# A change to a kernel

A Trainium2 kernel in raw Bass. Each change is traced through the code before it is run; then its result is given, and at the end why.

## The inputs

From the reference program:

~~~python
D_MODEL = 1024
BATCH = 1
SEQ = 512
DEPTH = 2
N_META = 16
CHUNK = 64
EPS = 1e-6
HG_HEADS = 4
HG_DIM = 128
HG_WIDTH = HG_HEADS * HG_DIM
RET_HEADS = 4
RET_DK = 32
RET_DV = 64
RET_QK_WIDTH = RET_HEADS * RET_DK
RET_V_WIDTH = RET_HEADS * RET_DV
ROPE_BASE = 10000.0
LRU_WIDTH = 256
LRU_BLOCKS = 4
LRU_BLOCK = LRU_WIDTH // LRU_BLOCKS
LRU_CONV = 4
LRU_C = 8.0
D_MIX = HG_WIDTH + RET_V_WIDTH + LRU_WIDTH
IN_SIZES = (HG_WIDTH, HG_WIDTH, HG_WIDTH, HG_WIDTH,
            RET_QK_WIDTH, RET_QK_WIDTH, RET_V_WIDTH, RET_V_WIDTH,
            LRU_WIDTH, LRU_WIDTH)
IN_COLS = sum(IN_SIZES)
IN_SPLITS = tuple(int(s) for s in np.cumsum(IN_SIZES)[:-1])
D_FF = 2816
FFN_CONV = 3
N_MIXERS = 2
N_ATTN_LAYERS = (DEPTH + 1) // 2
N_GMLP_LAYERS = DEPTH // 2
DIFF_HEADS = 8
DIFF_HEAD_DIM = D_MODEL // DIFF_HEADS // 2
DIFF_V_DIM = 2 * DIFF_HEAD_DIM
DIFF_QK_WIDTH = DIFF_HEADS * 2 * DIFF_HEAD_DIM
DIFF_V_WIDTH = DIFF_HEADS * DIFF_V_DIM
Q_BLOCK = 128
GMLP_GROUPS = 8
def setup_inputs(seed=0):
    out = dict(first_inputs(seed))
    for name, value in second_inputs(seed + 1).items():
        if name != "x":
            out[name + "_2"] = value
    return out
def setup_inputs(seed=0):
    import zlib
    import numpy as np
    out = dict(_drawn_inputs(seed))
    spreads = {}
    factors = {'lru_gate_a_b': 6.231, 'lru_gate_i_b': 4.59}
    for name, (base, spread) in spreads.items():
        noise = np.random.default_rng([zlib.crc32(name.encode()), seed]).standard_normal(out[name].shape)
        drawn = base * np.exp(spread * noise) if base else spread * noise
        out[name] = __import__('jax').numpy.asarray(drawn.astype(out[name].dtype))
    for name, factor in factors.items():
        out[name] = (out[name] * factor).astype(out[name].dtype)
    return out
~~~

## The kernel

This version passes the check below. Parts that the changes do not touch are left out, as marked.

~~~python
from contextlib import ExitStack
import numpy as np
import concourse.bass as bass
from concourse import mybir
F32 = mybir.dt.float32
F32R = mybir.dt.float32r
ALU = mybir.AluOpType
ACT = mybir.ActivationFunctionType
AX = mybir.AxisListType
ds = bass.ds
P = 128
D = 1024
KD = D // P
META, SEQ = 16, 512
T1 = META + SEQ
# ... lines 16 to 18 left out
NF = DFF // P
HF = NF // 2
EPS, LN_EPS = 1e-6, 1e-5
# ... lines 22 to 26 left out
HH, RH, RDK, RDV = 4, 4, 32, 64
# ... lines 28 to 30 left out
NG = GH // P
# ... lines 32 to 40 left out
def param_rows():
    rows = []
# ... lines 43 to 58 left out
ROWS = param_rows()
HALF_ROWS = 4
COL = {key: n for n, key in enumerate(ROWS)}
NROW_TILES = -(-len(ROWS) // P)
SQUARES = ["identity", "mean1024", "mean128", "mean64", "rotate", "causal", "future", "one"]
def constants():
# ... lines 65 to 81 left out
    squares = np.concatenate([sq[n] for n in SQUARES], 1).astype(f)
    masks = []
    for (_, n), levels in zip((CHUNKS[0], CHUNKS[1]), (LEVELS[0], MERGED)):
        parts = [np.eye(P)[:, :n]]
# ... lines 86 to 102 left out
    for sign, scale in ((1, 1.0), (-1, RDK ** -0.5)):
# ... lines 104 to 137 left out
    assert done == len(steps)
    return at
# ... lines 140 to 145 stand in the diff
    def __init__(self, name, slabs, kc, source, base, cols=P, half=0):
        self.name, self.slabs, self.kc, self.source, self.base = name, slabs, kc, source, base
        self.cols, self.half = cols, half
class Signal:
    def __init__(self, sem, events):
        self.sem = sem
        self.place = {e: n + 1 for n, e in enumerate(events)}
# ... lines 153 to 160 left out
def build(nc, a, out, upto=99):
    ctx = ExitStack()
    with ctx:
        def sb(name, cols, dt=F32):
            return ctx.enter_context(nc.sbuf_tensor(name, [P, cols], dt))
        def sem(name):
            return ctx.enter_context(nc.semaphore(name))
        h = sb("h", KD * T1)
        xhigh = sb("xhigh", KD * T1, F32R)
        xlow = sb("xlow", KD * T1, F32R)
        KC = HF
        raw = sb("raw", 2 * KC * P)
        whigh = sb("whigh", 2 * KC * P, F32R)
        wlow = sb("wlow", 2 * KC * P, F32R)
        fresh = sb("fresh", 2 * T1)
        sqr = sb("sqr", 2 * T1)
        acc = sb("acc", T1)
        rstd = sb("rstd", T1)
        par = sb("par", NROW_TILES * P)
        small = sb("small", 64)
        rcol = sb("rcol", 24)
        rcol2 = sb("rcol2", 24)
        squares = sb("squares_sb", len(SQUARES) * P)
# ... lines 184 to 186 left out
        def square(name, rows=P, cols=P):
            k = SQUARES.index(name) * P
            return squares[0:rows, k:k + cols]
        def blocks(T):
            m = T - T2
            return [(0, 0, m)] * (m > 0) + [(t, t, P) for t in range(m, T, P)]
# ... lines 193 to 195 left out
        class Region:
            def __init__(self, tag, start=0):
                self.tag, self.at = tag, start
            def sb(self, name, cols, dt=F32):
                t = nc.alloc_sbuf_tensor_at(f"{self.tag}_{name}", [P, cols], dt, offset=a0 + self.at)
                self.at += -(-cols * 4 // 32) * 32
                assert self.at <= left * 4, (self.tag, name, self.at, left * 4)
                return t
# ... lines 204 to 207 left out
        gatew = rt.sb("gatew", 8 * P)
        rg = Region("load")
# ... lines 210 to 215 stand in the diff
        q = rg.sb("q", HH * T1)
        v_at = rg.at
# ... lines 218 to 223 left out
        logf = rg.sb("logf", HH * T1)
        kk = rg.sb("kk", HH * T1)
        ro = rg.sb("ro", 2 * T1)
# ... lines 227 to 241 left out
        rg = Region("mixv", v_at)
# ... lines 243 to 245 left out
        rg = Region("mixr", ret_gate_at)
        rq = rg.sb("rq", T1)
        rk = rg.sb("rk", T1)
        rg = Region("mixa", lru_gate_at)
        la = rg.sb("la", 2 * T1)
        rg = Region("mixh")
        cv = rg.sb("cv", 2 * T1)
        li = rg.sb("li", 2 * T1)
        rg = Region("mixl", lev_at)
# ... lines 255 to 260 left out
        rg = Region("mixo", logf_at)
# ... lines 262 to 264 left out
        rg = Region("ffn")
# ... lines 266 to 275 left out
        rg = Region("att")
# ... lines 277 to 294 left out
        rg = Region("gm")
        vtok2 = rg.sb("vtok2", NG * T2)
        assert rg.at <= 2 * KD * T1 * 4
        rg = Region("gmo", 2 * KD * T1 * 4)
# ... lines 299 to 308 left out
        rg = Region("gmw", uu_at)
        wraw = rg.sb("wraw", 8 * P)
        bs = rg.sb("bs", 8 * P)
        rg = Region("store")
        otok = rg.sb("otok", KD * T2)
        big = ctx.enter_context(nc.psum_tensor("big", [P, 2048], F32))
        misc = ctx.enter_context(nc.psum_tensor("misc", [P, 2048], F32))
        BANK = 512
        stages = []
        def stage(name, slabs, kc, source, cols=P):
# ... lines 319 to 379 left out
        stages = [s for s in stages if s in used]
        n_slabs = stages[-1].base + stages[-1].slabs
        kc_of = [s.kc for s in stages for _ in range(s.slabs)]
        norm_of, tile_of, fill_of, unfresh, gain_of, x_of = {}, {}, {}, {}, {}, {}
# ... lines 384 to 418 left out
        for n, ph in enumerate(plan):
            if ph[0] in ("cffn", "ffn"):
                FFN_AT[n] = NF * len(FFN_AT)
# ... lines 422 to 427 stand in the diff
        h_loaded = sem("h_loaded")
# ... lines 429 to 431 left out
        slab_done, first_half = sem("slab_done"), sem("first_half")
        tile_out = [sem(f"tile_out{n}") for n in range(2)]
        squared, summed = sem("squared"), sem("summed")
        ms_done, rstd_ready = sem("ms_done"), sem("rstd_ready")
        rstd_spread, rstd_wide = sem("rstd_spread"), sem("rstd_wide")
        fresh_ready, xhigh_ready, x_ready = sem("fresh_ready"), sem("xhigh_ready"), sem("x_ready")
# ... lines 438 to 524 left out
        def hc(k, T=T1):
# ... lines 526 to 535 left out
        def wide(ps, slot, T):
            at0 = slot * 1024 + (BANK - parts(T)[0][1] if T > T2 else 0)
            return ps[:, at0:at0 + T]
        def parts(T):
            first = T // 2 + T // 2 % 2
            return [(0, first), (first, T - first)] if T > T2 else [(0, T)]
        def kept(n):
            return T1 if n < 3 else T2
        S_LB, S_OML, S_OMLS, S_SP, S_NSP, S_GQ, S_SUB, S_NLAM, S_TMP, S_FG = 0, 8, 16, 24, 28, 32, 33, 34, 36, 56
# ... lines 545 to 550 stand in the diff
        def next_of(n):
            m = n + 1
# ... lines 553 to 555 left out
        def load_slab(eng, st, s, i, n):
            if not isinstance(n, int) or n >= 2:
                eng.wait_ge(slab_split, n - 1)
            dst = raw[:, s * KC * P:s * KC * P + st.kc * P].rearrange("p (k c) -> p k c", c=st.cols)
            eng.dma_start(dst, st.source[s](i)).then_inc(raw_in[s], 16)
        par_loads = []
        n = 0
        while n < len(ROWS):
# ... lines 564 to 577 left out
            while k < m:
                e = min(m, (k // P + 1) * P)
                par_loads.append((rowt[k % P:k % P + e - k, k // P * P:(k // P + 1) * P], flat[k - n:e - n, :]))
# ... lines 581 to 583 left out
        @block.sync
        def _(eng):
# ... lines 586 to 591 stand in the diff
            eng.dma_start(level_masks[:, :], a["level_masks"]).then_inc(tab_in, 16)
            for k, name in enumerate(("attn_lambda_q1_2", "attn_lambda_k1_2", "attn_lambda_q2_2", "attn_lambda_k2_2")):
                eng.dma_start(lamv[:, k * AD:(k + 1) * AD], a[name][0].partition_broadcast(P)).then_inc(lam_in, 16)
            for st in stages:
                def pair(i, st=st):
# ... lines 597 to 603 stand in the diff
                            for half in range(2):
                                c0 = (l * 2 + g) * 2 * P
# ... lines 606 to 609 left out
                    repeat(eng, 1, st.slabs // 2, pair)
# ... lines 611 to 618 left out
        def _(eng):
            eng.memset(gatew[:, :], 0.0).then_inc(gate_zero, 1)
            for dst, src in par_loads[2::3]:
                eng.dma_start(dst, src).then_inc(par_in_soft, 16)
            for st in stages:
                def pair(i, st=st):
                    for s in range(2):
                        at0, n = s * KC * P, st.kc * P
                        eng.wait_ge(high_rounded, st.base + 2 * i + s + 1)
                        eng.tensor_tensor(wlow[:, at0:at0 + n], raw[:, at0:at0 + n],
                                          whigh[:, at0:at0 + n].bitcast(F32), ALU.subtract).then_inc(slab_split, 1)
                if st.name == "gv":
                    pair(0)
                    eng.wait_ge(slab_done, st.base)
# ... lines 633 to 640 left out
        def _(eng):
            def high_part(st, s, i):
# ... lines 643 to 645 left out
                if not isinstance(n, int) or n >= 2:
                    eng.wait_ge(slab_done, n - 1)
                eng.copy(whigh[:, at0:at0 + w], raw[:, at0:at0 + w]).then_inc(high_rounded, 1)
            def high_of(n):
                if n < n_slabs:
                    st = [s for s in stages if s.base <= n < s.base + s.slabs][0]
                    high_part(st, (n - st.base) % 2, (n - st.base) // 2)
            def slab_loop(st, body):
                last = st.slabs // 2 - 1
# ... lines 655 to 666 stand in the diff
                eng.wait_ge(fresh_ready, q + 1 - unfresh[n])
# ... lines 668 to 682 stand in the diff
                if m is None:
                    return
                T = norm_T[norm_of[m]]
                final = plan[m - 1][0] == "final"
                eng.wait_ge(tile_out[s], tiles_done)
                squares_free(norm_of[m], k)
# ... lines 689 to 711 left out
            def ffn(n, ph):
                T, drop = norm_T[norm_of[n]], norm_T[norm_of[n]] - kept(n)
                j0 = FFN_AT[n]
                for half in range(2):
# ... lines 716 to 718 left out
                    def body(i, ahead):
# ... lines 720 to 722 left out
                        if ph[0] == "cffn":
# ... lines 724 to 727 left out
                            eng.activation(zg[:, drop:T], wide(big, 0, T)[:, drop:T], ACT.Identity, bias=pdyn("ffn_conv_b", l, f),
                                           scale=pdyn("ffn_conv_w", l, 2 * 2 * NF + f)).then_inc(z_ready, 1)
# ... lines 730 to 733 left out
                            eng.activation(zu[:, drop:T], wide(big, 1, T)[:, drop:T], ACT.Identity,
                                           bias=pdyn("ffn_conv_b", l, NF + f),
                                           scale=pdyn("ffn_conv_w", l, 2 * 2 * NF + NF + f)).then_inc(z_ready, 1)
# ... lines 737 to 754 left out
            def mix(n, ph):
                l, first, outa, outb = ph[1], ph[2], ph[3], ph[4]
                s0, t0, q0 = first.base, tile_of[n], fill_of[n]
# ... lines 758 to 815 left out
                def out_copy(u):
# ... lines 817 to 822 left out
                    for n, i in enumerate(heads):
                        spare = junk[0:w, (n - 2) * P:(n - 1) * P] if n >= 2 else                             psel[0:w, 256 * (u % 2) + n * P:256 * (u % 2) + (n + 1) * P]
                        ins = eng.activation(spare, o[0:w, i * P:(i + 1) * P], ACT.Square,
                                             scale=float(P) ** -0.5,
                                             accum_out=osum[0:w, 4 * (c % 2) + i:4 * (c % 2) + i + 1])
                    ins.then_inc(osq_ready.sem, 1)
                def out_scale(c):
# ... lines 830 to 832 left out
                    for i in range(HH):
                        ins = eng.activation(o[0:w, i * P:(i + 1) * P], o[0:w, i * P:(i + 1) * P], ACT.Identity,
                                             scale=rcol[0:w, 20 + i:21 + i])
# ... lines 836 to 839 left out
                def out_place(c):
# ... lines 841 to 843 left out
                    eng.activation(by_chunk(q, c), src, ACT.Identity, scale=pcol("hg_norm_g", l)).then_inc(o_placed.sem, 1)
# ... lines 845 to 854 left out
                def ret_copy(c):
# ... lines 856 to 858 left out
                    eng.copy(ro[:, :].rearrange("p (i t) -> p i t", i=2)[:, :, tk:tk + w],
                             misc[:, at0:at0 + 2 * P].rearrange("p (i t) -> p i t", i=2)[:, :, 0:w]).then_inc(ro_ready.sem, 1)
                for i in range(6):
                    if i == 5:
                        eng.wait_ge(rvturned.sem, rvturned.at(l))
                        eng.copy(rvtok[0:META, 0:256], misc[0:META, 0:256])
# ... lines 865 to 873 stand in the diff
                eng.copy(rktok[0:META, 0:P], misc[0:META, 1280:1280 + P])
# ... lines 875 to 885 left out
                for p in range(2):
                    eng.wait_ge(gsig.sem, gsig.at(l, 1, "i"))
                    eng.activation(c1(la, p), c1(lr, p), ACT.Exp, scale=sm(S_NSP + 2 * l + p))
                    eng.activation(c1(lr, p), c1(lr, p), ACT.Tanh, scale=sm(S_SP + 2 * l + p)).then_inc(lru_exp.sem, 1)
# ... lines 890 to 904 left out
                for p in range(2):
                    eng.wait_ge(rcentred.sem, rcentred.at(l, p))
                    eng.activation(c1(rsqr, p), c1(ro, p), ACT.Square).then_inc(rsq.sem, 1)
# ... lines 908 to 915 left out
                def operand_high(j):
                    eng.wait_ge(rgated.sem if j < 2 else lgated.sem, rgated.at(l, j) if j < 2 else lgated.at(l, j - 2))
                    eng.copy(c1(xhigh, 4 + j), c1(ro, j) if j < 2 else c1(lh, j - 2)).then_inc(xhigh_ready, 1)
                for u in range(LAST):
# ... lines 920 to 923 left out
                    else:
                        eng.wait_ge(slab_done, s0 + MIX_TILES)
# ... lines 926 to 961 left out
            def attn(n, ph):
                first, outa, outb = ph[2], ph[3], ph[4]
                s0, t0, q0 = first.base, tile_of[n], fill_of[n]
# ... lines 965 to 981 left out
                def exps(i):
# ... lines 983 to 987 left out
                    for y, b in enumerate(bs):
                        L = (b + 1) * P
                        for c in range(2):
# ... lines 991 to 993 left out
                            ins = eng.activation(ex[:, lo:lo + L], misc[:, c * BANK + at0:c * BANK + at0 + L], ACT.Exp,
                                                 bias=top[:, k:k + 1], scale=alpha[:, ca:ca + 1],
                                                 accum_out=den[:, k:k + 1])
# ... lines 997 to 1043 left out
            def gmlp(n, ph):
# ... lines 1045 to 1051 left out
                def value_copy(m):
                    eng.wait_ge(g_turned, m + 1)
                    for j in range(4):
                        ins = eng.activation(vtok2[:, j * GH + m * P:j * GH + (m + 1) * P],
                                             misc[:, (m % 2) * BANK + j * P:(m % 2) * BANK + (j + 1) * P], ACT.Identity,
                                             accum_out=vsum[:, j * NG + m:j * NG + m + 1])
                    ins.then_inc(g_tok, 1)
                def variance(half, j):
# ... lines 1060 to 1063 left out
                    eng.activation(sqr[:, 0:1024], vtok2[:, at0:at0 + 1024], ACT.Square, scale=float(GH) ** -0.5,
                                   bias=shift[:, 4 * half + j:4 * half + j + 1],
                                   accum_out=var2[:, 4 * half + j:4 * half + j + 1]).then_inc(g_var, 1)
# ... lines 1067 to 1124 left out
        def _(eng):
            step = [0]
            def link(ins):
                step[0] += 1
                ins.then_inc(small_step, 1)
                eng.wait_ge(small_step, step[0])
            def small_parameters(part):
# ... lines 1132 to 1160 left out
                if part == 2:
# ... lines 1162 to 1183 left out
                    assert step[0] == SMALL_AT[2], step[0]
                if part == 3:
                    eng.wait_ge(small_act, 3)
                    fg, f1 = (par[:, COL[key]:COL[key] + KD] for key in (("final_norm_g", None, 0), ("ffn1_norm_2", 0, 0)))
                    link(eng.tensor_tensor(sm(S_FG, KD), fg, f1, ALU.mult))
# ... lines 1189 to 1201 stand in the diff
                t = tmp[:, 0:dst.shape[-1]]
                at = ((0 if ahead is None else ahead) + roots[0]) * ROOT_STEPS
                bits = dst.bitcast(mybir.dt.int32)
                def step(m, ins):
                    ins.then_inc(root_step, 1)
                    eng.wait_ge(root_step, at + m + 1)
                step(0, eng.tensor_scalar(dst, src, eps, None, ALU.add))
                step(1, eng.tensor_scalar(bits, bits, -0.5, float(ROOT_BITS), ALU.mult, ALU.add))
                step(2, eng.scalar_tensor_tensor(out=t, in0=src, scalar=eps, in1=dst, op0=ALU.add, op1=ALU.mult))
                step(3, eng.tensor_tensor(t, t, dst, ALU.mult))
                step(4, eng.scalar_tensor_tensor(out=t, in0=t, scalar=ROOT_P, in1=t, op0=ALU.add, op1=ALU.mult))
                step(5, eng.scalar_tensor_tensor(out=dst, in0=t, scalar=ROOT_Q, in1=dst, op0=ALU.add, op1=ALU.mult))
                step(6, eng.scalar_tensor_tensor(out=t, in0=src, scalar=eps, in1=dst, op0=ALU.add, op1=ALU.mult))
                step(7, eng.scalar_tensor_tensor(out=t, in0=t, scalar=-0.5, in1=dst, op0=ALU.mult, op1=ALU.mult))
                eng.scalar_tensor_tensor(out=dst, in0=t, scalar=1.5, in1=dst, op0=ALU.add, op1=ALU.mult
                                         ).then_inc(done, 1)
                if ahead is None:
                    roots[0] += 1
            def give(q, write):
                if q >= 2:
                    eng.wait_ge(x_ready, q - 1)
                write(q % 2).then_inc(fresh_ready, 1)
            def split_low(q, high, low):
                eng.wait_ge(xhigh_ready, q + 1)
# ... lines 1226 to 1233 stand in the diff
            def low_of(n, k, T):
                xh, xl = x_of[n]
                eng.wait_ge(xhigh_ready, fill_of[n] + k + 1)
                eng.scalar_tensor_tensor(out=c1(xl, k, T), in0=hc(k, T), scalar=gain(n, k),
                                         in1=c1(xh, k, T).bitcast(F32), op0=ALU.mult, op1=ALU.subtract
                                         ).then_inc(x_ready, 1)
            def final_root(j):
                step = [0]
                def chain(ins):
# ... lines 1243 to 1249 stand in the diff
                chain(eng.tensor_tensor(rcol2[:, 12:16], rcol2[:, 8:12], misc[:, 4:8], ALU.mult))
                root(rcol[:, 4:8], rcol2[:, 12:16], EPS, final_r, rcol2)
                eng.wait_ge(final_r, 2)
                eng.tensor_tensor(rcol[:, 8:12], rcol[:, 0:4], rcol[:, 4:8], ALU.mult).then_inc(rstd_ready, 1)
# ... lines 1254 to 1271 stand in the diff
                halves_done(st, s, i)
                eng.tensor_tensor(hc(2 * i + s, T), wide(big, s, T), hc(2 * i + s, T), ALU.add
# ... lines 1274 to 1277 left out
            def residual(st, n, tile0, T, scale=None, bias=None, per_tile=1, last=True, late=0):
# ... lines 1279 to 1286 left out
                def body(i):
                    for s in range(2):
# ... lines 1289 to 1291 left out
                        else:
                            eng.wait_ge(slab_done, st.base + per_tile * (k + 1) + (late if isinstance(k, int) and k == 0 else 0))
                        ps = wide(big, s, T)
                        if bias:
                            ins = eng.scalar_tensor_tensor(out=hc(k, T), in0=ps, scalar=bias(k), in1=hc(k, T),
                                                           op0=ALU.add, op1=ALU.add)
                        elif scale:
                            ins = eng.scalar_tensor_tensor(out=hc(k, T), in0=ps, scalar=scale, in1=hc(k, T),
                                                           op0=ALU.mult, op1=ALU.add)
                        else:
                            ins = eng.tensor_tensor(hc(k, T), ps, hc(k, T), ALU.add)
# ... lines 1303 to 1372 left out
            def mix(n, ph):
                l, first, outa, outb = ph[1], ph[2], ph[3], ph[4]
                s0, t0, q0 = first.base, tile_of[n], fill_of[n]
# ... lines 1376 to 1378 left out
                def scale(i):
                    eng.wait_ge(slab_done, s0 + i + 1)
                    dst = None
                    for lo, t, m in ((TILE_RQ, rq, 1), (TILE_RK, rk, 1), (TILE_RV, rv, 2), (TILE_HF, kk, 4),
                                     (TILE_HQ, q, 4), (TILE_HI, v, 4), (TILE_RG, ret_gate, 2),
                                     (TILE_LY, lru_gate, 2), (TILE_HG, hg_gate, 4)):
                        if lo <= i < lo + m:
                            dst = c1(t, i - lo)
                    if dst is None:
                        c = i - TILE_LX
                        dst = lx[:, c * XP + TAPS - 1:(c + 1) * XP]
                    eng.tensor_tensor(dst, wide(big, i % 2, T1), rstd[:, 0:T1], ALU.mult).then_inc(tile_out[i % 2], 1)
# ... lines 1391 to 1413 left out
                def product(u, j):
# ... lines 1415 to 1432 left out
                    for half, src in ((0, kk), (1, q))[r == 1:]:
                        ins = eng.tensor_tensor(dst[:, :, :, half, :], cut(src, r)[:, :, :, half, :],
# ... lines 1435 to 1447 left out
                def select(u):
# ... lines 1449 to 1452 left out
                    step = P if c == 0 else BANK
# ... lines 1454 to 1470 left out
                def carry(u):
# ... lines 1472 to 1477 left out
                    for n, i in enumerate(heads):
                        s_i = state[:, i * P:(i + 1) * P]
                        ins = eng.scalar_tensor_tensor(
# ... lines 1481 to 1504 left out
                def rope(x):
# ... lines 1506 to 1510 left out
                    eng.tensor_tensor(rtmp[:, 0:T1], wide(misc, x, T1), sin, ALU.mult).then_inc(rope_step.sem, 1)
# ... lines 1512 to 1562 left out
                def ret_carry(c):
# ... lines 1564 to 1566 left out
                        eng.tensor_copy(rstate[:, :], u).then_inc(rstate_ready.sem, 1)
                    else:
# ... lines 1569 to 1577 stand in the diff
                ret_query(0)
                scale(4)
                conv(0)
                scale(5)
                conv(1)
                scale(6)
                scale(7)
# ... lines 1585 to 1612 left out
                for p in range(2):
                    eng.wait_ge(rmean.sem, rmean.at(l, p))
                    eng.tensor_tensor(c1(ro, p), c1(ro, p), wide(misc, p, T1), ALU.subtract).then_inc(rcentred.sem, 1)
# ... lines 1616 to 1620 left out
                root(rcol[:, 0:20], misc[:, 0:20], EPS, rrstd.sem, rcol2)
# ... lines 1622 to 1631 left out
                def operand_low(j):
                    eng.wait_ge(xhigh_ready, qo + j + 1)
                    eng.tensor_tensor(c1(xlow, 4 + j), c1(ro, j) if j < 2 else c1(lh, j - 2),
                                      c1(xhigh, 4 + j).bitcast(F32), ALU.subtract).then_inc(x_ready, 1)
                for u in range(LAST):
# ... lines 1637 to 1645 left out
                    if u == 6:
                        eng.wait_ge(gates_ready.sem, gates_ready.at(l, "ret"))
                        for p in range(2):
                            eng.wait_ge(rnormed.sem, rnormed.at(l, p))
                            eng.tensor_tensor(c1(ro, p), c1(ro, p), c1(ret_gate, p), ALU.mult).then_inc(rgated.sem, 1)
# ... lines 1651 to 1673 left out
            def attn(n, ph):
                first, outa, outb = ph[2], ph[3], ph[4]
# ... lines 1676 to 1682 stand in the diff
                        eng.tensor_copy(arep[:, 8 * x:8 * x + 8].rearrange("p (j c) -> p j c", c=2),
                                        arow[:, :].unsqueeze(2).to_broadcast([P, 4, 2])).then_inc(arep_step, 1)
# ... lines 1685 to 1723 left out
                def combine(i):
# ... lines 1725 to 1744 left out
                    for y, (lo, L) in enumerate(spans):
                        A = c2(aa, sl, L, lo)
                        eng.wait_ge(astep, base + 3 + y)
                        ins = eng.scalar_tensor_tensor(out=A, in0=ex[:, sl * 1024 + lo:sl * 1024 + lo + L],
# ... lines 1749 to 1787 left out
            def gmlp(n, ph):
                sv, su, sa, sb2, sc = ph[2:]
                t0, q0 = tile_of[n], fill_of[n]
# ... lines 1791 to 1897 left out
        def _(eng):
            ident = square("identity")
            def slab(s, kc, xh, xl, T, slot, x0=0, width=T1, start=True, stop=True, before=None):
# ... lines 1901 to 1910 left out
                mm.then_inc(slab_done, 1)
            def slab_ready(n):
                eng.wait_ge(slab_split, n + 1)
# ... lines 1914 to 1922 left out
            def first_pair(st, tile0, T, q0, width=T1, X=None, n=None, spread=True):
                xh, xl = X or (xhigh, xlow)
                for step in range(KD + LAG):
                    if step in (0, LAG):
                        slab_ready(st.base + step // LAG)
                        slot_free(step // LAG, tile0 // 2)
                    if n is not None and step == MEANS_AT:
                        norm_means(n)
                    if n is not None and spread and step == SPREAD_AT:
                        norm_spread(n)
                    if step < KD:
                        eng.wait_ge(x_ready, q0 + step + 1)
                    for s, k in ((0, step), (1, step - LAG)):
                        if not 0 <= k < KD:
                            continue
                        for y, (w, x) in enumerate(((whigh, xh), (whigh, xl), (wlow, xh))):
                            for c, cn in parts(T):
                                mm = eng.matmul(wide(big, s, T)[:, c:c + cn],
                                                w[:, (s * KC + k) * P:(s * KC + k + 1) * P],
                                                x[:, k * width + c:k * width + c + cn],
                                                start=k == 0 and y == 0, stop=k == KD - 1 and y == 2)
                        if k == KD - 1:
                            mm.then_inc(slab_done, 1)
            def operand(q0):
                return lambda k: eng.wait_ge(x_ready, q0 + k + 1)
# ... lines 1948 to 1952 left out
            def row_spread(dst, slot, col, T, heads=1):
                for j, (_, lo, w) in enumerate(blocks(T)):
                    at0 = slot * 1024 + (BANK + T2 - T if T > T2 else 0)
                    for i in range(heads):
                        r = P // heads
                        c = col + j * heads + i
                        mm = eng.matmul(dst[i * r:(i + 1) * r, at0 + lo:at0 + lo + w],
                                        rcol[:, c:c + 1].to_broadcast([P, r]), square("identity", P, w),
                                        start=True, stop=True)
                return mm
# ... lines 1963 to 1969 stand in the diff
                    mm = column_means(misc, 4, "mean1024", acc2, T)
                mm.then_inc(ms_done, 1)
            def norm_spread(n):
                j = norm_of[n]
                T = norm_T[j]
                eng.wait_ge(rstd_ready, wide_of[j] + 1)
                mm = row_spread(misc, 0, 0, T)
                if plan[n - 1][0] == "final":
                    mm = row_spread(misc, 1, 8, T)
                mm.then_inc(rstd_spread, 1)
            def spread(dst, mat, src, T):
# ... lines 1981 to 2008 stand in the diff
                    eng.wait_ge(store_copied, k - 1)
                for j in range(4):
                    mm = eng.transpose(misc[:, (k % 2) * BANK + j * P:(k % 2) * BANK + (j + 1) * P],
                                       h[:, k * T1 + META + j * P:k * T1 + META + (j + 1) * P], ident)
                mm.then_inc(store_turned, 1)
            def ffn(n, ph):
                T, K = norm_T[norm_of[n]], kept(n)
# ... lines 2016 to 2038 left out
            def mix(n, ph):
                l, first, outa, outb = ph[1], ph[2], ph[3], ph[4]
                s0, t0, q0 = first.base, tile_of[n], fill_of[n]
                def tile_wait(i):
                    eng.wait_ge(tile_out[i % 2], (t0 + i) // 2 + 1)
# ... lines 2044 to 2122 left out
                def out_turn(c):
# ... lines 2124 to 2127 left out
                    for i in range(HH):
                        src = htok[c % 2][0:w, i * P:(i + 1) * P]
                        dst = misc[:, BANK + i * P:BANK + i * P + w]
                        mm = eng.transpose(dst, src, ident) if w == P else eng.matmul(
# ... lines 2132 to 2137 stand in the diff
                def ret_values():
                    for p in range(2):
                        tile_wait(TILE_RV + p)
                    eng.wait_ge(rope_step.sem, rope_step.at(l, "k", 0))
                    for c, (tk, w) in enumerate(CHUNKS):
# ... lines 2143 to 2157 left out
                def lru_gates(p):
# ... lines 2159 to 2162 left out
                    for x in range(2):
# ... lines 2164 to 2166 left out
                        spread(wide(misc, x, T1), gatew[:, w0:w0 + P], c1(cv, p), T1).then_inc(gated.sem, 1)
# ... lines 2168 to 2177 left out
                def ret_apply(c):
# ... lines 2179 to 2192 left out
                                        rp[0:w, i * w:(i + 1) * w], start=c == 0, stop=True)
                    if c < len(CHUNKS) - 1:
# ... lines 2195 to 2201 stand in the diff
                tile(4)
# ... lines 2203 to 2220 left out
                for p in range(2):
                    spread(wide(misc, p, T1), square("mean64"), c1(ro, p), T1).then_inc(rmean.sem, 1)
# ... lines 2223 to 2229 left out
                for p in range(2):
                    row_spread(misc, p, 10 * p, T1, heads=2).then_inc(rspread.sem, 1)
# ... lines 2232 to 2279 left out
            def attn(n, ph):
                first, outa, outb = ph[2], ph[3], ph[4]
                s0, t0, q0 = first.base, tile_of[n], fill_of[n]
# ... lines 2283 to 2500 left out
~~~

## The check

Each version is built for the chip and then run in the instruction-level simulator with its race detector on. The run must end, and the outputs must be finite and agree with the reference within bounds. A version can fail by a data race, a semaphore race, a deadlock, NaN or inf, wrong values, a read of memory that it has not written, or a refusal by the build. The simulator fills memory that was never written with NaN and refuses most reads of bytes that still belong to an earlier tile. The race detector takes semaphore waits and drains, with what follows from them, as order. Queue order serves between TensorE's matmuls and transposes, except in the row-tile case below; on another engine it does not order a compute instruction's write after an earlier compute instruction's read, whatever the distance. It also counts as data races, when nothing orders them, two engines on one PSUM bank and 32-partition quadrant, reads included; two matmuls from different row tiles of one tiling mode into one bank and quadrant; and two Pool instructions in which different Q7 cores both read or both write the same 16 partitions, the cores being counted from each operand's start partition. A wait on an engine's compute instruction covers its earlier compute instructions. Most reads of SBUF or PSUM bytes last written under another tensor's name are refused, padding included.

## Change 1, to the kernel above

~~~diff
--- before.py
+++ after.py
@@ -140,6 +140,7 @@
 EARLY_AT = early_steps()
 EARLY_DONE = {(j, s): h for h, steps in EARLY_AT.items() for x, j, s, k in steps if x == 0 and k == EARLY - 1}
 LAG = 4
+AHEAD = 5
 MEANS_AT, SPREAD_AT = 6, 8
 SMALL_AT = (3, 16, 38)
 class Stage:
@@ -210,6 +211,7 @@
         rowt = rg.sb("rowt", NROW_TILES * P)
         xin = rg.sb("xin", 5 * D)
         lamv = rg.sb("lamv", 4 * AD)
+        gfirst = rg.sb("gfirst", KD)
         rg = Region("mix")
         XP = T1 + TAPS - 1
         hg_gate = rg.sb("hg_gate", HH * T1)
@@ -422,6 +424,8 @@
         x_in = [sem(f"x_in{n}") for n in range(5)]
         par_in, tab_in, gatew_in, lam_in, ws_in = [sem(n) for n in ("par_in", "tab_in", "gatew_in", "lam_in", "ws_in")]
         gate_zero, squares_in, par_in_soft = sem("gate_zero"), sem("squares_in"), sem("par_in_soft")
+        ident_in, gfirst_in, gfirst_turned = sem("ident_in"), sem("gfirst_in"), sem("gfirst_turned")
+        gfirst_ready, rows_zero, rows_squared = sem("gfirst_ready"), sem("rows_zero"), sem("rows_squared")
         x_turned, par_turned = sem("x_turned"), sem("par_turned")
         par_ready, small_step = sem("par_ready"), sem("small_step")
         small_act = sem("small_act")
@@ -545,6 +549,8 @@
         def sm(c, n=1):
             return small[:, c:c + n]
         def gain(n, k):
+            if n == 0:
+                return gfirst[:, k:k + 1]
             if plan[n - 1][0] == "final":
                 return small[:, ds(S_FG + k, 1)]
             return pdyn(*gain_of[n], k)
@@ -586,6 +592,9 @@
             eng.dma_start(xin[0:META, 0:D], a["meta_tokens"]).then_inc(x_in[0], 16)
             for j in range(4):
                 eng.dma_start(xin[:, (j + 1) * D:(j + 2) * D], a["x"][0, P * j:P * j + P, :]).then_inc(x_in[j + 1], 16)
+            for s in range(2):
+                load_slab(eng, stages[0], s, 0, s)
+            eng.dma_start(squares[:, P:], a["squares"][:, P:]).then_inc(squares_in, 16)
             for dst, src in par_loads[1::3]:
                 eng.dma_start(dst, src).then_inc(par_in, 16)
             eng.dma_start(rotary[:, :], a["rotary"]).then_inc(tab_in, 16)
@@ -597,7 +606,6 @@
                     for s in range(2):
                         load_slab(eng, st, s, i, st.base + 2 * i + s)
                 if st.base == 0:
-                    pair(0)
                     eng.wait_ge(gate_zero, 1)
                     for l in L2:
                         for g, name in enumerate(("lru_gate_a_w", "lru_gate_i_w")):
@@ -655,12 +663,13 @@
                 body(0, lambda s: high_part(st, s, 1))
                 repeat(eng, 1, last, lambda i: body(i, lambda s: high_part(st, s, i + 1)))
                 body(last, lambda s: high_of(st.base + 2 * last + s + 2))
-            eng.dma_start(squares[:, :], a["squares"]).then_inc(squares_in, 16)
-            for dst, src in par_loads[0::3]:
+            eng.dma_start(squares[:, 0:P], a["squares"][:, 0:P]).then_inc(ident_in, 16)
+            eng.dma_start(*par_loads[0]).then_inc(gfirst_in, 16)
+            for dst, src in par_loads[3::3]:
                 eng.dma_start(dst, src).then_inc(par_in, 16)
             def squares_free(j, k):
                 if not isinstance(k, int) or k >= 2:
-                    eng.wait_ge(summed, 9 * j + k)
+                    eng.wait_ge(summed, 9 * (j - 1) + k)
             def squares_of(j, k, s, T):
                 eng.activation(c1(sqr, s, T), hc(k, T), ACT.Square).then_inc(squared, 1)
             def split_fresh(n, q, dst):
@@ -668,15 +677,18 @@
                 n = dst.shape[-1]
                 eng.copy(dst, c1(fresh, q % 2, n)).then_inc(xhigh_ready, 1)
             SMALL_EXPS = ((S_TMP, S_TMP, 8), (S_TMP + 8, S_TMP + 8, 4), (S_TMP + 12, S_TMP + 12, 2))
+            eng.wait_ge(rows_zero, 1)
+            for j in range(5):
+                eng.wait_ge(x_in[j], 16)
+                rows = P if j else META
+                eng.activation(sqr[0:rows, 0:D], xin[0:rows, j * D:(j + 1) * D], ACT.Square, scale=float(D) ** -0.5,
+                               accum_out=rcol[0:rows, 8 + j:9 + j]).then_inc(rows_squared, 1)
+            high_of(0)
+            eng.wait_ge(gfirst_ready, 1)
             for k in range(KD):
+                if k == 2:
+                    high_of(1)
                 eng.wait_ge(h_loaded, k + 1)
-                squares_free(0, k)
-                squares_of(0, k, k % 2, T1)
-            high_of(0)
-            eng.wait_ge(par_ready, NROW_TILES)
-            for k in range(KD):
-                if k == KD // 2:
-                    high_of(1)
                 eng.activation(c1(xhigh, k), hc(k), ACT.Identity, scale=gain(0, k)).then_inc(xhigh_ready, 1)
             def after_residual(n, k, s, tiles_done):
                 m = next_of(n)
@@ -865,9 +877,9 @@
                         eng.copy(rvtok[:, 256:1280], misc[:, 256:1280]).then_inc(rvtok_ready.sem, 1)
                         conv_start(0)
                     ahead(i)
-                    if n == 0 and i < len(SMALL_EXPS):
-                        src, dst, cols = SMALL_EXPS[i]
-                        eng.wait_ge(small_step, SMALL_AT[i])
+                    if n == 0 and 1 <= i <= len(SMALL_EXPS):
+                        src, dst, cols = SMALL_EXPS[i - 1]
+                        eng.wait_ge(small_step, SMALL_AT[i - 1])
                         eng.activation(sm(dst, cols), sm(src, cols), ACT.Exp).then_inc(small_act, 1)
                 conv_start(1)
                 eng.wait_ge(rkturned.sem, rkturned.at(l))
@@ -1189,13 +1201,13 @@
                     link(eng.tensor_tensor(sm(S_NLAM), sm(S_TMP + 13), sm(S_TMP + 12), ALU.subtract))
                     link(eng.tensor_scalar(sm(S_NLAM), sm(S_NLAM), LAM_INIT, None, ALU.subtract))
             def clear_sum(j, T):
-                if j:
-                    eng.wait_ge(ms_done, j)
+                if j > 1:
+                    eng.wait_ge(ms_done, j - 1)
                     eng.wait_ge(root_step, roots[0] * ROOT_STEPS)
                 eng.memset(acc[:, 0:T], 0.0).then_inc(summed, 1)
             def add_squares(j, k, s, T):
-                eng.wait_ge(squared, 8 * j + k + 1)
-                eng.wait_ge(summed, 9 * j + 1 + k)
+                eng.wait_ge(squared, 8 * (j - 1) + k + 1)
+                eng.wait_ge(summed, 9 * (j - 1) + 1 + k)
                 eng.tensor_tensor(acc[:, 0:T], acc[:, 0:T], c1(sqr, s, T), ALU.add).then_inc(summed, 1)
             roots = [0]
             def root(dst, src, eps, done, tmp=acc, ahead=None):
@@ -1226,8 +1238,12 @@
                 n = high.shape[-1]
                 eng.tensor_tensor(low, c1(fresh, q % 2, n), high.bitcast(F32), ALU.subtract).then_inc(x_ready, 1)
             def norm_root(j, T):
-                eng.wait_ge(ms_done, j + 1)
-                root(rcol[:, 0:len(blocks(T))], misc[:, 0:len(blocks(T))], EPS, rstd_ready, rcol2)
+                if j:
+                    eng.wait_ge(ms_done, j)
+                    root(rcol[:, 0:len(blocks(T))], misc[:, 0:len(blocks(T))], EPS, rstd_ready, rcol2)
+                else:
+                    eng.wait_ge(rows_squared, 5)
+                    root(rcol[:, 0:5], rcol[:, 8:13], EPS, rstd_ready, rcol2)
                 eng.wait_ge(rstd_spread, wide_of[j] + 1)
                 eng.tensor_copy(rstd[:, 0:T], by_block(misc, 0, T)).then_inc(rstd_wide, 1)
                 eng.wait_ge(rstd_wide, wide_of[j] + 1)
@@ -1243,7 +1259,7 @@
                     step[0] += 1
                     ins.then_inc(final_step, 1)
                     eng.wait_ge(final_step, step[0])
-                eng.wait_ge(ms_done, j + 1)
+                eng.wait_ge(ms_done, j)
                 root(rcol[:, 0:4], misc[:, 0:4], EPS, final_r, rcol2)
                 eng.wait_ge(final_r, 1)
                 chain(eng.tensor_tensor(rcol2[:, 8:12], rcol[:, 0:4], rcol[:, 0:4], ALU.mult))
@@ -1254,18 +1270,21 @@
                 eng.wait_ge(rstd_spread, wide_of[j] + 1)
                 eng.tensor_copy(rstd[:, 0:T2], by_block(misc, 1, T2)).then_inc(rstd_wide, 1)
                 eng.wait_ge(rstd_wide, wide_of[j] + 1)
-            clear_sum(0, T1)
+            eng.memset(rcol[:, 8:13], 0.0).then_inc(rows_zero, 1)
+            eng.wait_ge(gfirst_turned, 1)
+            eng.tensor_copy(gfirst[:, :], misc[:, 0:KD]).then_inc(gfirst_ready, 1)
+            eng.wait_ge(gfirst_ready, 1)
             for k in range(KD):
                 eng.wait_ge(x_turned, k + 1)
                 eng.tensor_copy(hc(k), misc[:, (k % 2) * 1024 + 496:(k % 2) * 1024 + 1024]).then_inc(h_loaded, 1)
-            for k in range(KD):
-                add_squares(0, k, k % 2, T1)
-            eng.wait_ge(par_turned, NROW_TILES)
-            for n in range(NROW_TILES):
-                eng.tensor_copy(par[:, n * P:(n + 1) * P], misc[:, n * P:(n + 1) * P]).then_inc(par_ready, 1)
-            eng.wait_ge(par_ready, NROW_TILES)
-            for k in range(KD):
-                low_of(0, k, T1)
+                if k:
+                    low_of(0, k - 1, T1)
+            low_of(0, KD - 1, T1)
+            def parameters():
+                eng.wait_ge(par_turned, NROW_TILES)
+                for n in range(NROW_TILES):
+                    eng.tensor_copy(par[:, n * P:(n + 1) * P], misc[:, n * P:(n + 1) * P]).then_inc(par_ready, 1)
+                eng.wait_ge(par_ready, NROW_TILES)
             def halves_done(st, s, i):
                 eng.wait_ge(slab_done if s else first_half, (st.base if s else st.half) + i + 1)
             def partial_tile(st, T, i, s):
@@ -1569,9 +1588,12 @@
                         eng.wait_ge(rstate_ready.sem, rstate_ready.at(l, c - 1))
                         eng.tensor_tensor(rstate[:, :], u, rstate[:, :], ALU.add).then_inc(rstate_ready.sem, 1)
                 for i in range(4):
-                    if n == 0:
+                    scale(i)
+                    if n == 0 and i == 1:
+                        parameters()
+                        small_parameters(0)
+                    if n == 0 and i:
                         small_parameters(i)
-                    scale(i)
                 eng.memset(lx[:, :].rearrange("p (c t) -> p c t", c=2)[:, :, 0:TAPS - 1], 0.0).then_inc(pad_zero.sem, 1)
                 rope(0)
                 rope(1)
@@ -1676,7 +1698,7 @@
                 s0, t0, q0 = first.base, tile_of[n], fill_of[n]
                 SX, VX = 3 * BANK, big[:, 3 * BANK:4 * BANK]
                 def row_root():
-                    eng.wait_ge(ms_done, norm_of[n] + 1)
+                    eng.wait_ge(ms_done, norm_of[n])
                     root(arow[:, :], misc[:, 0:4], EPS, arow_ready, rcol2)
                     eng.wait_ge(arow_ready, 1)
                     for x in range(2):
@@ -1963,7 +1985,7 @@
             def norm_means(n):
                 j = norm_of[n]
                 T = norm_T[j]
-                eng.wait_ge(summed, 9 * (j + 1))
+                eng.wait_ge(summed, 9 * j)
                 mm = column_means(misc, 0, "mean1024", acc, T)
                 if plan[n - 1][0] == "final":
                     eng.wait_ge(summed2, 9)
@@ -1981,28 +2003,59 @@
                 for c, n in parts(T):
                     mm = eng.matmul(dst[:, c:c + n], mat, src[:, c:c + n], start=True, stop=True)
                 return mm
-            eng.wait_ge(squares_in, 16)
+            eng.wait_ge(ident_in, 16)
+            eng.wait_ge(gfirst_in, 16)
+            eng.matmul(misc[:, 0:KD], rowt[0:KD, 0:P], square("identity", KD, KD), start=True, stop=True
+                       ).then_inc(gfirst_turned, 1)
             for j in range(5):
                 eng.wait_ge(x_in[j], 16)
-            for k in range(KD):
+            def x_turn(k):
                 at0 = (k % 2) * 1024 + 496
                 if k >= 2:
                     eng.wait_ge(h_loaded, k - 1)
+                if k == 0:
+                    eng.wait_ge(gfirst_ready, 1)
                 eng.matmul(misc[:, at0:at0 + META], xin[0:META, k * P:(k + 1) * P], square("identity", META, META),
                            start=True, stop=True)
                 for j in range(4):
                     mm = eng.transpose(misc[:, at0 + META + P * j:at0 + META + P * (j + 1)],
                                        xin[:, (j + 1) * D + k * P:(j + 1) * D + (k + 1) * P], ident)
                 mm.then_inc(x_turned, 1)
-            eng.wait_ge(par_in, 16 * len(par_loads[0::3] + par_loads[1::3]))
-            eng.wait_ge(par_in_soft, 16 * len(par_loads[2::3]))
-            eng.wait_ge(h_loaded, KD)
-            for n in range(NROW_TILES):
-                rows = min(P, len(ROWS) - n * P)
-                eng.matmul(misc[:, n * P:(n + 1) * P], rowt[0:rows, n * P:(n + 1) * P], square("identity", rows, P),
-                           start=True, stop=True).then_inc(par_turned, 1)
-            eng.wait_ge(par_ready, NROW_TILES)
-            eng.wait_ge(tab_in, 32)
+            def par_turn():
+                eng.wait_ge(par_in, 16 * (len(par_loads[0::3] + par_loads[1::3]) - 1))
+                eng.wait_ge(par_in_soft, 16 * len(par_loads[2::3]))
+                eng.wait_ge(squares_in, 16)
+                eng.wait_ge(tab_in, 32)
+                eng.wait_ge(rstd_wide, 1)
+                for n in range(NROW_TILES):
+                    rows = min(P, len(ROWS) - n * P)
+                    eng.matmul(misc[:, n * P:(n + 1) * P], rowt[0:rows, n * P:(n + 1) * P],
+                               square("identity", rows, P), start=True, stop=True).then_inc(par_turned, 1)
+            def begin(st):
+                for k in range(AHEAD):
+                    x_turn(k)
+                for step in range(KD + LAG):
+                    if step in (0, LAG):
+                        slab_ready(step // LAG)
+                    if step == KD:
+                        eng.wait_ge(rstd_ready, 1)
+                        row_spread(misc, 0, 0, T1).then_inc(rstd_spread, 1)
+                    if step < KD:
+                        eng.wait_ge(x_ready, step + 1)
+                    for s, k in ((0, step), (1, step - LAG)):
+                        if not 0 <= k < KD:
+                            continue
+                        for y, (w, x) in enumerate(((whigh, xhigh), (whigh, xlow), (wlow, xhigh))):
+                            for c, cn in parts(T1):
+                                mm = eng.matmul(wide(big, s, T1)[:, c:c + cn],
+                                                w[:, (s * KC + k) * P:(s * KC + k + 1) * P],
+                                                x[:, k * T1 + c:k * T1 + c + cn],
+                                                start=k == 0 and y == 0, stop=k == KD - 1 and y == 2)
+                        if k == KD - 1:
+                            mm.then_inc(slab_done, 1)
+                    if AHEAD + step < KD:
+                        x_turn(AHEAD + step)
+                par_turn()
             def store_turn(k, tile0):
                 eng.wait_ge(tile_out[k % 2], (tile0 + k) // 2 + 1)
                 if k >= 2:
@@ -2132,6 +2185,7 @@
                             dst, src, square("identity", w, w), start=True, stop=True)
                     mm.then_inc(oturned.sem, 1)
                 def rotate():
+                    eng.wait_ge(par_ready, NROW_TILES)
                     for x, t in enumerate((rq, rk)):
                         tile_wait(TILE_RQ + x)
                         spread(wide(misc, x, T1), square("rotate"), t, T1).then_inc(rotated.sem, 1)
@@ -2195,7 +2249,10 @@
                         mm = eng.matmul(misc[:, 3 * BANK:3 * BANK + 256], rktok[0:w, c * P:(c + 1) * P],
                                         rvtok[0:w, c * 256:(c + 1) * 256], start=True, stop=True)
                     mm.then_inc(rapplied.sem, 1)
-                first_pair(first, t0, T1, q0, n=n)
+                if n == 0:
+                    begin(first)
+                else:
+                    first_pair(first, t0, T1, q0, n=n)
                 tile(2)
                 tile(3)
                 rotate()
~~~

### Trace

1. Hunks in order.
- `AHEAD = 5` is added.
- `gfirst` (8 columns) joins the "load" region after `rowt`, `xin`, `lamv`.
- Six semaphores are added.
- `gain(0, k)` now reads `gfirst`.
- Sync loads slabs 0 and 1 early and `squares[:, P:]`; `pair(0)` goes.
- ACT loads the identity and `par_loads[0]` on their own semaphores. `squares_free` shifts by one norm. ACT's start now squares token rows of `xin` into `sqr` with sums in `rcol[:, 8:13]`.
- The small exps move from i=0..2 to i=1..3.
- DVE: `clear_sum`, `add_squares`, `norm_root`, `final_root` and `row_root` shift by one. The prologue interleaves `low_of`, and `parameters()` moves into `mix`.
- PE: `norm_means` shifts. `gfirst` is turned into `misc[:, 0:8]`. `x_turn`, `par_turn` and `begin` replace the prologue, and `rotate` waits `par_ready`.

2. Loads. ACT issues `par_loads[0]` on `gfirst_in` and `par_loads[3::3]` on `par_in`; sync issues `1::3`. The PE waits `16 * (len(0::3 + 1::3) - 1)`, which is exactly that sum. PE waited `gfirst_in` earlier, so `par_turn`'s read of rows 0:8 is covered. Whether `par_loads[0]` holds all eight rows of the first norm's gain rests on lines 43 to 58 and 564 to 577, left out.

3. Slabs. `load_slab(eng, stages[0], s, 0, s)` has n = 0, 1, so it takes no `slab_split` wait, as the removed pair(0) did. `repeat(eng, 1, ...)` starts at pair 1, so nothing is loaded twice.

4. Can the prologue deadlock? DVE: memset `rcol`, `rows_zero` 1, then wait `gfirst_turned`. PE: `ident_in`, `gfirst_in`, matmul, no DVE wait before it. DVE copies, `gfirst_ready` 1. PE x_turn(0), x_turn(1); x_turn(2) waits `h_loaded` 1, x_turn(3) 2, x_turn(4) 3.
DVE: k=0 copies h0; k=1 copies h1, then low_of(0) waits `xhigh_ready` 1. ACT needs `rows_zero`, the five x loads, slab 0 raw, `gfirst_ready` and `h_loaded` 1; all come. DVE k=2 gives `h_loaded` 3, which lets x_turn(4) go.

5. PE step 0 waits `slab_split` 1 (Pool after `high_of(0)`) and `x_ready` 1. Step 4 waits `slab_split` 2; ACT runs `high_of(1)` at k==2, needing only slab 1's load. Middle trip: `x_ready` 5 needs low_of(4), after the copy of h5, hence x_turn(5), issued at step 0. Last: step 7 needs low_of(7), after x_turn(7), issued at step 2. No cycle.

6. PSUM in the prologue. `gfirst` sits in bank 0, and x_turn(0) writes columns 496:1024, banks 0 and 1. `if k == 0: eng.wait_ge(gfirst_ready, 1)` puts it after DVE's read. x_turn(1) uses 1520:2048, banks 2 and 3. Later ones wait `h_loaded` k-1. At step 8 `row_spread(misc, 0, ...)` writes banks 0 and 1; PE has passed `x_ready` 8, and a DVE wait covers the earlier copies. Closed.

7. Row sums. D = 1024 fits `sqr`'s 1056 columns. Scale `D**-0.5` squared gives the mean. Column 8 for META has 16 rows; the other 112 come from the memset, ordered by `rows_zero`. `norm_root` waits `rows_squared` 5 and reads all of `rcol[:, 8:13]`, initialised. `root` writes columns 0:5, and `blocks(528)` is (0,0,16),(16,..),(144,..),(272,..),(400,..): block j takes column j, matching `xin` piece j. Values agree.

8. The five row activations write the same `sqr[:, 0:1024]` with only `x_in` waits between. Is that an unordered write pair? The PSUM page of the Trainium skill calls ScalarE's queue strict FIFO, but that alone is issue order. Nothing ever reads these values of `sqr`. In the passing code `out_copy` gives each head its own spare, which raises the suspicion. Yet the passing ACT code reads `c1(lr, p)` into `la` and then overwrites `lr` in place with no wait. The check's text names a write after a read, not a write after a write. This stays an open risk, not a finding. Later `squares_of` writes follow many cross-engine waits.

9. Norm counts. For norm 1, `add_squares` waits `squared` k+1 and `summed` 1+k; `clear_sum(1)` gives `summed` 1, and `norm_means` waits 9. `squares_free(1, 2)` waits `summed` 2, that is the clear and the add of tile 0. `ms_done` for norm j is its j-th increment, so `ms_done, j` in `norm_root`, `final_root` and `row_root` is consistent. `clear_sum(2)` waits `ms_done` 1. For norm 1 no earlier `norm_means` has read `acc`.

10. The gain operand. `gfirst` is written by DVE, waited by DVE itself and by ACT before use. Its low_of(k-1) reads of `h` are ordered through `xhigh_ready`, whose ACT instruction waited `h_loaded`.

11. par_turn. It waits `rstd_wide` 1, so DVE has finished with `misc`. DVE `parameters()` waits `par_turned`; PE meanwhile runs tile(2), tile(3) in `big`, then `rotate` waits `par_ready` before touching `misc`. tile(2) needs `tile_out[0]` 1 and tile(3) `tile_out[1]` 1: scale(0) and scale(1) precede `parameters()`. No cycle.

12. Small exps. DVE order: scale(0), scale(1), parameters, part 0 (`small_step` 3), part 1, scale(2), part 2, scale(3), part 3. ACT at i=1 waits 3 after ahead(1), which needs `slab_done` no later than begin's 2. i=2 follows ahead(2), needing tile(2), `slab_done` 3; tile(2) needs the slab from ahead(0). i=3 follows ahead(3), needing tile(3). DVE's part 3 waits `small_act` 3, and ACT's third exp waits 38 from part 2. No cycle on the printed lines.

13. Do scale(0..3) overwrite load data still needed? `rowt` is at byte 0, under `hg_gate`, which is written late; `cv` at "mixh" is written after `rvturned`, which follows PE's `par_ready` wait. `q` ends at 16896, where `v_at` stands. `xin` and `lamv` end past 22 KB; `xin` has no readers after `x_turned` 8 and `rows_squared` 5, both waited by DVE. `lamv` starts at 21504 or later for two or more row tiles. A two-tile `rv` at the head of "mixv" would end at 21120. That placement (lines 218-245) is left out, so it cannot be confirmed.

14. Tables. `squares_in` and `tab_in` are waited by PE before `par_turn`; rope follows `rotated`, after `par_ready`. ACT's dropped `par_ready` wait: its next uses follow `small_step` or `rvturned`, both after `par_ready`.

15. Weighing: no certain fault was met. The riskiest new access is `rowt` and `misc` in `par_turn`, closed by `eng.wait_ge(rstd_wide, 1)` and `rotate`'s `par_ready` wait. The residual risks are a race over the repeated `sqr` writes and the unseen layout. The forecast is a pass.

Verdict before the run: it passes the check (chance of passing: 73 in 100).

### Result

The version failed with a data race.

~~~text
RaceCondition: Single-core race (core 0)
WRITE(sqr) without proper synchronization with prior op WRITE(sqr) which is Activation instruction #18, but this WRITE is only synchronized with Activation instructions through #0.
Prior Instruction I-2369 : ACT Activation wait:S[x_in0]>=16 out=[dt.float32@sqr_set:[[1056, 16], [1, 1024]], dt.float32@rcol_set+8:[[24, 16], [1, 1]]] in=[dt.float32@load_xin_53_set:[[5120, 16], [1, 1024]], 0, 0.03125, 0] func=ActivationFunctionType.Square  update:S[rows_squared]++1
Current Instruction I-2371 : ACT Activation wait:S[x_in1]>=16 out=[dt.float32@sqr_set:[[1056, 128], [1, 1024]], dt.float32@rcol_set+9:[[24, 128], [1, 1]]] in=[dt.float32@load_xin_53_set+1024:[[5120, 128], [1, 1024]], 0, 0.03125, 0] func=ActivationFunctionType.Square  update:S[rows_squared]++1
Prior Instruction Traceback:
  File
~~~

## Trying a fix

Step 8 left this pair open as a risk. The message shows ACT I-2369 (j=0, `x_in0`) and I-2371 (j=1, `x_in1`) both writing `sqr` columns 0:1024 on partitions 0:16, the later one ordered with Activation only through #0, while the prior write is #18. The change's new `eng.activation(sqr[0:rows, 0:D], ...)` sets this off: its destination does not vary with `j`, and between trips only `x_in[j]`, a load's count, is waited. Issue order on ACT does not show this checker that the earlier write is complete when the later one is issued. The same pair recurs for j=2, 3 and 4. A repair that keeps `sqr` as the destination has to order each row write after the one before. `rows_squared` already counts them, so a wait for `j` inside the loop mends all four pairs; `sqr`'s 1056 columns cannot hold five separate 1024-column outputs. The traceback is cut.

~~~diff
--- before.py
+++ after.py
@@ -682,4 +682,6 @@
                 eng.wait_ge(x_in[j], 16)
                 rows = P if j else META
+                if j:
+                    eng.wait_ge(rows_squared, j)
                 eng.activation(sqr[0:rows, 0:D], xin[0:rows, j * D:(j + 1) * D], ACT.Square, scale=float(D) ** -0.5,
                                accum_out=rcol[0:rows, 8 + j:9 + j]).then_inc(rows_squared, 1)
~~~

Before trip `j`, exactly `j` increments of `rows_squared` have been issued, so the wait can be met and closes all four write pairs. DVE's wait for 5 keeps its count, and no space is added. The first race stopped the run early, so a later fault may still show: the placement of `rowt` and `lamv` under the mixer's tensors, the rows held by `par_loads[0]`, or `acc` in `clear_sum(1)`. The printed orders there hold, so a pass is likelier. Chance of passing: 77 in 100.

The patched version passed the check.

The run confirms that the wait ends the reported race and that the rest passes; the patched version was not run on a chip. The patch ends the race by adding real order between consecutive row squares. The destination does vary in its partitions with `j`, by `rows = P if j else META`; its columns do not. The fears about `rowt`, `lamv` and `acc` did not come true in this check.

## Why change 1 failed

The deciding rule comes from the check's text, which takes semaphore waits and drains as order and gives queue order only to TensorE. Before the change, `squares_free(0, k)` kept a reused half of `sqr` behind DVE's add, which itself waits `squared`.

Only the checker objects: these squares are never read, `squares_of` rewrites `sqr` before `add_squares` reads it, and the sums go to separate columns.

The trace in hindsight. Step 8 went wrong. It reached the exact place, "The five row activations write the same `sqr[:, 0:1024]` with only `x_in` waits between", and then left it as "an open risk, not a finding". It assumed that a write after a write on ACT might be exempt because the check's text names only a write after a read. That text also says what counts as order, and an `x_in` wait orders a DMA, not an earlier activation.

Its precedent does not fit either: the activation that overwrites `lr` itself reads the same `c1(lr, p)` in place, while the row squares do not read `sqr`.

The printed code pointed the other way. `out_copy` picks a different `spare` for each head. The change dropped the prologue's `squares_free` call and gave ACT no wait on `rows_squared`; only DVE waited on it, in `norm_root`.

Step 15 repeated the risk and still forecast a pass. The trace named no second fault, and the patched version showed none.

To carry over. When a change lets two instructions of one engine other than TensorE write the same bytes, as a loop of activations kept only for `accum_out` does, check that the outputs have their own bytes or that order stands between the writes. That order may be a drain or a wait that covers the earlier write, direct or through another engine. A wait that covers only a load does not order them for this checker, even if nobody reads the values.
